# One hybrid recurrent and convolutional mixer layer with a gated feed-forward network

A Trainium2 kernel in Tile, and a series of changes to it. Each change is traced through the code, then its result is given.

Weights stream from HBM through `raw` tiles. Each fp32 block is split into a high and a low `F32R` part, and three matmuls per product (high-high, high-low, low-high) accumulate in PSUM. The mixer walks `PROG` and adds its output into `x1`; `ffn` then walks `FG`: plain groups ("p"), groups that form each 2 by 2 block product from the seven products in `PROD` ("s"), and a plain tail ("t") over the last four hidden tiles. Hidden tiles go to the DRAM tiles `hd`, `done_d` sums the down projection in three rounds into the DRAM tiles `xa` and `xb`, and `load_xp` brings the sums back for the tail and the final norm. Pools give each tag a fixed number of slots, and the framework derives semaphores from the recorded accesses of SBUF, PSUM and DRAM tiles.

## The inputs

The reference program's inputs, by name, type and shape:

~~~text
x_prompt: float32 [1, 512, 2048]
x_sample: float32 [8, 8, 2048]
state_lru_h: float32 [1, 8, 1536]
state_lru_conv: float32 [1, 8, 3, 1536]
state_sconv: float32 [1, 8, 2, 1024]
state_ffn_conv: float32 [1, 8, 2, 6144]
meta_tokens: float32 [16, 2048]
g_mix: float32 [1, 2048]
w_in: float32 [1, 2048, 6144]
conv_a_w: float32 [1, 4, 1536]
conv_a_b: float32 [1, 1536]
w_gate_a: float32 [1, 12, 128, 128]
b_gate_a: float32 [1, 1536]
w_gate_x: float32 [1, 12, 128, 128]
b_gate_x: float32 [1, 1536]
lru_lambda: float32 [1, 1536]
conv_b_w: float32 [1, 3, 1024]
g_out_a: float32 [1, 1536]
g_out_b: float32 [1, 1024]
w_o: float32 [1, 2560, 2048]
g_ffn: float32 [1, 2048]
w_up: float32 [1, 2048, 12288]
conv_f_w: float32 [1, 3, 6144]
conv_f_b: float32 [1, 6144]
w_down: float32 [1, 6144, 2048]
g_final: float32 [2048]
~~~

## The kernel

This version passes the check below. Parts that the changes do not touch are left out, as marked.

~~~python
from contextlib import ExitStack
import concourse.bass as bass
import concourse.tile as tile
from concourse import mybir
from concourse._compat import with_exitstack
F32 = mybir.dt.float32
F32R = mybir.dt.float32r
AF = mybir.ActivationFunctionType
ALU = mybir.AluOpType
P = 128
EPS = 1e-6
NM, NP, DB, DS = 16, 512, 8, 8
T = NM + NP + DB * DS
TP = NM + NP
KD = 16
NA, NB, NF = 12, 8, 48
NFA = 32
T0 = 12
URGENT = 130
NWARM = 8
AHEAD = 5
T1 = 16
NTM = T - T0
NTF = T - T1
_CSTS = [("g_mix", KD), ("lam", NA), ("caw", NA * 4), ("cab", NA), ("bga", NA), ("bgx", NA),
         ("cbw", NB * 3), ("go", NA + NB), ("gf", KD), ("cfw", NF * 3), ("cfb", NF),
         ("gz", KD), ("sh", NA * 8), ("src", NA * 24), ("ssc", NB * 16)]
CO = {}
# ... lines 29 to 32 left out
NCST = _o
NC1 = CO["sh"][0]
SO = {}
# ... lines 36 to 39 left out
NST = _o
WAIT_F = 8
WAIT_A, WAIT_B = 27, 18
SEQ = ["A", "B", "A", "A", "B"] * 4
OCH = [4, 3, 4, 4, 2, 3]
FIRST = 3
GATE_AT = (9, 11)
PARTS = [(0, 304), (304, 576)]
CUT = [(0, a, a + 9, 22) for a in (4, 5, 6, 7, 8, 8, 9, 9)]
NSL = 9
NWB = 4
NRAW = 3
TAILW = (4, 5, 0, 1)
NPL = 4
NTL = 4
H1, H2 = NTM // 2, NTF // 2
def program():
    prog = []
    blocks = []
    na = nb = 0
    for s in SEQ:
        if s == "A":
            blocks.append(("A", na))
            na += 1
        else:
            blocks.append(("B", nb))
            nb += 1
    def ft_steps(job, col, src):
        return [((src, k, col), job, k, k == KD - 1) for k in range(KD)]
    def mixer_jobs(b):
        kind, n = b
        if kind == "A":
            return [ft_steps(("xa", n), n, "w_in"), ft_steps(("ga", n), NA + n, "w_in")]
        return [ft_steps((nm, n), 2 * NA + o + n, "w_in")
                for nm, o in (("gc", NB), ("vb", 2 * NB), ("gb", 0))]
    def gate_steps(n):
        return [(("w_gate_a", n, 0), ("gr", n), 0, True), (("w_gate_x", n, 0), ("gi", n), 0, True)]
    def interleave(jobs):
        out = []
        for k in range(KD):
            for j in jobs:
                out.append(j[k])
        return out
    bounds = []
    e = 0
    for c in OCH:
        bounds.append((e, e + c))
        e += c
    nxt = 0
    def ochunk(c):
        a, z = bounds[c]
        out = []
        for f in range(KD):
            for j in range(a, z):
                kind, n = blocks[j]
                row = n if kind == "A" else NA + n
                out.append((("w_o", row, f), ("o", c, f), j, j == z - 1, j == a))
        return out
    todo = []
    for b in blocks:
        js = mixer_jobs(b)
        for j in js:
            todo.append(("ft", j))
        if b[0] == "A":
            todo.append(("g", gate_steps(b[1])))
        todo.append(("end", None))
    head = [t for t in todo if t[0] == "ft"][:FIRST]
    prog += interleave([t[1] for t in head])
    owed = []
    def put(steps):
        for n, t in enumerate(steps):
            prog.append(t)
            if owed and n in GATE_AT:
                prog.append(owed.pop(0))
    i = 0
    for kind, t in todo:
# ... lines 116 to 120 left out
        else:
            while nxt < len(OCH) - 2 and bounds[nxt][1] <= i:
                put(ochunk(nxt))
                nxt += 1
            i += 1
    while nxt < len(OCH):
        put(ochunk(nxt))
        nxt += 1
    return prog
PROG = program()
SPL = 4
RAW = 2 * SPL
GROUPS = [list(range(i, min(i + SPL, len(PROG)))) for i in range(0, len(PROG), SPL)]
POOLQ = range(20, len(GROUPS), 3)
NU = -(-len(GROUPS) // 2)
def ffn_groups():
    gs = []
    for r in range(NPL // 2):
        cols = [(0, 1), (NF, NF + 1)][r]
        for k0 in range(0, KD, 4):
            gs.append(("p", (r, k0), [("w_up", k, c) for k in range(k0, k0 + 4) for c in cols]))
    units = []
    for m in range(NPL // 4, NF // 2):
        for nm, o in (("f", 0), ("v", NF)):
            units += [((nm, m), k, "w_up", o + 2 * m) for k in range(KD // 2)]
    for s in range(3):
        for p in range(KD // 2):
            units += [(("d", s, p), k, "w_down", 2 * p) for k in range(CUT[p][s], CUT[p][s + 1])]
    for i in range(0, len(units), 2):
        two = units[i:i + 2]
        gs.append(("s", [u[:2] for u in two],
                   [(src, 2 * k + kk, f + ff) for kk, ff in ((1, 1), (0, 0), (1, 0), (0, 1))
                    for _, k, src, f in two]))
    for f in range(0, KD, 2):
        gs.append(("t", f, [("w_down", NF - NTL + j, ff) for ff in (f, f + 1) for j in range(NTL)]))
    return gs
FG = ffn_groups()
PROD = {"P1": (0, 2), "P2": (1, 0), "R7": (2, 3), "R4": (3, 6), "Q3": (4, 1), "P6": (5, 5),
        "P5": (6, 4)}
BANKS = (("P6",), ("P2", "Q3"), ("P1", "R7"), ("P5", "R4"))
def ffn(ctx, tc, xstack, one, dram, x1, rstd, ones, epst, warm, cv, wf, sfc, out, fst):
    nc = tc.nc
    V, A, G = nc.vector, nc.scalar, nc.gpsimd
    M, AD, SU = ALU.mult, ALU.add, ALU.subtract
    def tt(o, a, b, op, e=None):
        return (e or V).tensor_tensor(out=o, in0=a, in1=b, op=op)
    def stt(o, a, s, b, op0, op1):
        V.scalar_tensor_tensor(out=o, in0=a, scalar=s, in1=b, op0=op0, op1=op1)
    def act(o, a, f, **k):
        A.activation(out=o, in_=a, func=f, **k)
    def smp(t, o, per):
        return t[:, o:o + DB * per].rearrange("p (b s) -> p b s", b=DB)
    def smp2(t, o, per):
        return t[:, :, o:o + DB * per].rearrange("p g (b s) -> p g b s", b=DB)
    urgent = lambda: tc.high_priority(offset=URGENT)
    pool = lambda n, b=1, **k: ctx.enter_context(
        tc.tile_pool(name=n, bufs=b, reuse_waits="tile", **k))
    xq_p = pool("xq")
    sl = pool("slots")
    raw_p = pool("fraw", NRAW)
    dbl = pool("dbl", 3, space=bass.MemoryType.PSUM)
    sgl = pool("sgl", 2, space=bass.MemoryType.PSUM)
    psd = lambda: dbl.tile([P, 2, 512], F32, tag="dbl", name="dbl")
    pss = lambda: sgl.tile([P, 512], F32, tag="sgl", name="sgl")
    MP = TP - T0
    CP = NTM
    raws, spls = {}, {}
    state = {"raw": 0, "spl": 0}
    tail = {}
    def load():
        q = state["raw"]
        t = raw_p.tile([P, 16, P], F32, tag="raw", name="raw")
        nc.sync.dma_start(out=t[:, 0:8], in_=wf[q])
        raws[q] = t
        state["raw"] += 1
    def prep():
        q, u = divmod(state["spl"], 2)
        while state["raw"] < min(q + NRAW, len(FG)):
            load()
        t = raws.pop(q) if u else raws[q]
        kind, i, _ = FG[q]
        if kind == "s":
            r = t.rearrange("p (s c) f -> p s (c f)", s=8)
            if u == 0:
                tt(r[:, 4:6], r[:, 2:4], r[:, 0:1].to_broadcast([P, 2, 2 * P]), AD)
                tt(r[:, 6], r[:, 5], r[:, 2], AD)
                tt(r[:, 7], r[:, 6], r[:, 1], AD)
            src, n = r[:, 1:8, u * P:u * P + P], 7
        else:
            src, n = t[:, 4 * u:4 * u + 4], 4
        if kind == "t":
            if u == 0:
                g = i // 2
                tag = TAILW[g // 2]
                if g % 2 == 0:
                    for c in "hl":
                        tail[c] = sl.tile([P, 16, P], F32R, tag=f"{c}{tag}", name="t" + c)
                tail[g] = [tail[c][:, 8 * (g % 2):8 * (g % 2) + 8] for c in "hl"]
                hi, lo = tail[g]
                act(hi, t[:, 0:8], AF.Copy)
                tt(lo, t[:, 0:8], hi.bitcast(F32), SU)
            spls[q, u] = None
        else:
            hi = w_p.tile([P, n, P], F32R, tag="wh", name="wh")
            lo = w_p.tile([P, n, P], F32R, tag="wl", name="wl")
            act(hi, src, AF.Copy)
            tt(lo, src, hi.bitcast(F32), SU)
            spls[q, u] = hi, lo
        state["spl"] += 1
    def weights(q, ahead=NWB - 1):
        with tc.high_priority(offset=100):
            while state["spl"] <= min(2 * q + ahead, 2 * len(FG) - 1):
                prep()
        return spls.pop((q, 0)), spls.pop((q, 1))
    xd = [dram.tile([P, 2, NTM], F32, name=f"xd{p}") for p in range(KD // 2)]
    xa = [dram.tile([P, 4, H2], F32, name=f"xa{p}") for p in range(KD // 2)]
    xb = [dram.tile([P, 4, H2], F32, name=f"xb{p}") for p in range(KD // 2)]
    hd = [dram.tile([P, 2, NTF], F32, name=f"hd{m}") for m in range(NF // 2)]
    qa = xq_p.tile([P, 2, NTM], F32, tag="sb", name="qa")
    qb = xq_p.tile([P, 2, NTM], F32, tag="xt", name="qb")
    wq = [qa[:, 0], qa[:, 1], qb[:, 0], qb[:, 1]]
    ssq = wq[0]
    ph, pl = {}, {}
    for k in range(KD):
        kp, o = divmod(k, 2)
        if o == 0:
            ph[kp] = sl.tile([P, 2, NTM], F32R, tag=f"h{kp}", name="ph")
            pl[kp] = sl.tile([P, 2, NTM], F32R, tag=f"l{kp}", name="pl")
        v = x1[k][:, T0:T]
        act(ph[kp][:, o], v, AF.Copy, scale=cv("gf", k))
        stt(pl[kp][:, o], v, cv("gf", k), ph[kp][:, o].bitcast(F32), M, SU)
        sq = wq[1 + k % 3] if k else ssq
        act(sq, v, AF.Square)
        if k:
            tt(ssq, ssq, sq, AD, G)
        nc.gpsimd.dma_start(out=xd[kp][:, 1 - o], in_=v)
        nc.gpsimd.dma_start(out=xa[kp][:, 2 * o:2 * o + 2], in_=v[:, T1 - T0:])
    xstack.close()
    w_p = pool("fw", NWB)
    rp = pool("r", side="right")
    ip = pool("ri", 2, side="right")
    fa = rp.tile([P, NF, 18], F32, tag="st", name="fa")
    def norm(mm):
        with tc.issue_after(mm.ins):
            a = [pss(), pss()]
            for h in range(2):
                nc.tensor.matmul(a[h][:, 0:H1], ones, ssq[:, h * H1:(h + 1) * H1], start=True, stop=True)
        o = rp.tile([P, 2, 658], F32, tag="o", name="vn")
# ... lines 269 to 278 left out
    def forms(kp, j, sb, H):
        x = xq_p.tile([P, 4, H], F32, tag="xt", name="xt")
        tt(x[:, 0:2], sb[:, 3:4].to_broadcast([P, 2, H]), sb[:, 1:3], SU)
        tt(x[:, 2], sb[:, 2], x[:, 0], SU)
        tt(x[:, 3], sb[:, 0], x[:, 2], SU)
        if j < 8:
            t = [sl.tile([P, 7, H], F32R, tag=f"{c}{j}", name="f" + c) for c in "hl"]
            t = [(c[:, 0:3], c[:, 3:7]) for c in t]
        else:
            t = [(rp.tile([P, 3, H], F32R, tag=a, name="f" + c), rp.tile([P, 4, H], F32R, tag=z, name="f" + c))
                 for a, z, c in (("v", "o", "h"), ("st", "fb", "l"))]
        for i, s in ((0, sb[:, 0:3]), (1, x)):
            act(t[0][i], s, AF.Copy)
            tt(t[1][i], s, t[0][i].bitcast(F32), SU)
        fx[kp] = [[(c[0][:, i] if i < 3 else c[1][:, i - 3]) for i in range(7)] for c in t]
    def build_x(kp):
        xr = rp.tile([P, 2, NTM], F32, tag=("v", "e23")[kp % 2], name="xr")
        nc.gpsimd.dma_start(out=xr, in_=xd[kp])
        sb = xq_p.tile([P, 4, H1], F32, tag="sb", name="sb")
        s2 = sb.rearrange("p (o h) m -> p o (h m)", o=2)
        for o in range(2):
            stt(s2[:, o], xr[:, o], cv("gf", 2 * kp + 1 - o), rstd[:, 0:NTM], M, M)
        forms(kp, kp, sb, H1)
    sbs = {}
    def load_h(kp):
        tag = "e23" if kp in (1, 3) else "sb"
        sbs[kp] = (xq_p if tag == "sb" else rp).tile([P, 4, H2], F32, tag=tag, name="sb")
        nc.gpsimd.dma_start(out=sbs[kp], in_=hd[kp].rearrange("p g (h m) -> p (g h) m", h=2))
    def build_h(kp):
        forms(kp, kp % NSL, sbs.pop(kp), H2)
        nxt = kp + 2 if kp < 2 else kp + 1 if 3 <= kp < CUT[0][3] - 1 else None
        if nxt is not None:
            load_h(nxt)
    live = {}
    def conv(m, b):
        o = rp.tile([P, 2, 658], F32, tag="o", name="fo")
        act(smp2(b, CP, 10)[:, :, :, 2:10], smp2(b, MP, 8), AF.Copy)
        for g in (0, 1):
            n = 2 * m + g
            act(o[:, g, 0:656], b[:, g, 2:658], AF.Copy, scale=cv("cfw", 3 * n))
            for k in (1, 2):
                stt(o[:, g, 0:656], b[:, g, 2 + k:658 + k], cv("cfw", 3 * n + k), o[:, g, 0:656], M, AD)
        G.tensor_copy(out=fa[:, 2 * m:2 * m + 2, 0:2], in_=b[:, :, MP - 2:MP])
        G.tensor_copy(out=fa[:, 2 * m:2 * m + 2, 2:18].rearrange("p g (b s) -> p g b s", b=DB),
                      in_=smp2(b, MP, 8)[:, :, :, 6:8])
        for g in (0, 1):
            n = 2 * m + g
            act(b[:, g, 0:NP], o[:, g, 0:NP], AF.Gelu_apprx_tanh, bias=cv("cfb", n))
            act(smp(b[:, g], NP, 8), smp(o[:, g], CP - 2, 10)[:, :, 0:8], AF.Gelu_apprx_tanh,
                bias=cv("cfb", n))
        live["g", m] = b
    def gate_tile(m):
        b = rp.tile([P, 2, CP + 80], F32, tag="fb", name="fb")
        i = ip.tile([P, 2, 16], F32, tag="ia", name="ia")
        nc.gpsimd.dma_start(out=i, in_=sfc[:, 32 * m:32 * m + 32].rearrange("p (g c) -> p g c", g=2))
        G.tensor_copy(out=smp2(b, CP, 10)[:, :, :, 0:2], in_=i.rearrange("p g (b s) -> p g b s", b=DB))
        return b
    def hidden(m, v):
        b = live.pop(("g", m))
        c = v[:, :, T1 - T0:NTM]
        tt(c, c, b[:, :, 0:NTF], M)
        for g in range(2):
            nc.gpsimd.dma_start(out=hd[m][:, 1 - g], in_=c[:, g])
    def combine(t, ps):
        e = rp.tile([P, H1], F32, tag="e6", name="e6")
        s6, dq, dp, dr = ps
        for g in range(2):
            live["c", g] = t[:, g, 0:NTM].rearrange("p (h m) -> p h m", h=2)
        c11, c12 = (live["c", 0][:, h] for h in range(2))
        c21, c22 = (live["c", 1][:, h] for h in range(2))
        w = lambda d: d[:, :, 0:H1]
        n = t.shape[2]
        flat = t.rearrange("p g m -> p (g m)")
        off = flat[:, H1:H1 + 2 * (n - H1)].rearrange("p (g m) -> p g m", g=2)[:, :, 0:H1]
        with urgent():
            act(e, s6[:, 0:H1], AF.Copy)
            act(c11, dq[:, 0, 0:H1], AF.Copy)
            act(c22, dq[:, 1, 0:H1], AF.Copy)
            act(c12, dq[:, 1, 0:H1], AF.Copy, scale=-1.0)
            act(c21, dq[:, 0, 0:H1], AF.Copy, scale=-1.0)
            tt(off, w(dp), off, AD)
            tt(c11, dp[:, 0, 0:H1], c11, AD)
            tt(c22, dp[:, 1, 0:H1], c22, AD)
            tt(off, w(dr), off, AD)
            tt(off, off, e.unsqueeze(1).to_broadcast([P, 2, H1]), AD)
    def done_f(m, ps):
        b = gate_tile(m)
        combine(b, ps)
        conv(m, b)
    def done_v(m, ps):
        v = rp.tile([P, 2, NTM], F32, tag="v", name="v")
        combine(v, ps)
        hidden(m, v)
    def plain(t, pss_):
        with urgent():
            for g, p in enumerate(pss_):
                for h in range(2):
                    c = slice(h * H1, (h + 1) * H1)
                    tt(t[:, g, c], p[h], rstd[:, c], M)
    def plain_f(m, pss_):
        b = gate_tile(m)
        plain(b, pss_)
        conv(m, b)
    def plain_v(m, pss_):
        v = rp.tile([P, 2, NTM], F32, tag="v", name="v")
        plain(v, pss_)
        hidden(m, v)
    def done_d(s, p, ps):
        s6, dq, dp, dr = ps
        e6 = rp.tile([P, H2], F32, tag="e6", name="e6")
        e23 = rp.tile([P, 4, H2], F32, tag="e23", name="e23")
        e17 = rp.tile([P, 4, H2], F32, tag="e17", name="e17")
        w = lambda d: d[:, :, 0:H2]
        with urgent():
            act(e6, s6[:, 0:H2], AF.Copy)
            act(e23[:, 0:4:3], w(dq), AF.Copy)
            act(e23[:, 1], dq[:, 1, 0:H2], AF.Copy, scale=-1.0)
            act(e23[:, 2], dq[:, 0, 0:H2], AF.Copy, scale=-1.0)
            tt(e17[:, 1:3], w(dp), e6.unsqueeze(1).to_broadcast([P, 2, H2]), AD)
            act(e17[:, 0:4:3], w(dp), AF.Copy)
            tt(e17[:, 1:3], w(dr), e17[:, 1:3], AD)
        nc.gpsimd.dma_start(out=xa[p], in_=e23, accum_op=AD)
        if s:
            nc.gpsimd.dma_start(out=xb[p], in_=e17, accum_op=AD)
        else:
            nc.gpsimd.dma_start(out=xb[p], in_=e17)
    kh, kl = [], []
    def last_hidden():
        ts = []
        for c in range(NTL // 2):
            ts.append(xq_p.tile([P, 2, NTF], F32, tag=("sb", "xt")[c], name="kf"))
            nc.gpsimd.dma_start(out=ts[c], in_=hd[NF // 2 - NTL // 2 + c])
        for c, t in enumerate(ts):
            h = sl.tile([P, 2, NTF], F32R, tag=f"h{6 + c}", name="kh")
            l = sl.tile([P, 2, NTF], F32R, tag=f"l{6 + c}", name="kl")
            act(h, t, AF.Copy)
            tt(l, t, h.bitcast(F32), SU)
            for j in range(2):
                kh.append(h[:, 1 - j])
                kl.append(l[:, 1 - j])
    HPL = ((0, H1), (H1, H1))
    mm = None
    units = [u for g in FG if g[0] == "s" for u in g[1]]
    left = {}
    for j, k in units:
        left[j] = left.get(j, 0) + 1
    total = dict(left)
    lastc = ("v", NF // 2 - 1)
    lastu = {}
    for j, k in units:
# ... lines 429 to 435 left out
    due = {}
    for k in range(CUT[0][3]):
        u = (lastc, k) if k < 8 else lastu[k - NSL] if k >= NSL else (lastc, 7)
        before = jobs[jobs.index(first[k]) - 1]
        e = [j for j, kk in units].index(before)
        due.setdefault(max(units.index(u), e if k > 3 else 0), []).append(k)
    nunit = 0
    ps = None
    xp = {}
    def load_xp(p, pl_, tag):
        xp[p] = pl_.tile([P, 2, NTF], F32, tag=tag, name="xp")
        w = xp[p].rearrange("p f (h m) -> p (f h) m", h=2)
        nc.gpsimd.dma_start(out=w, in_=xa[p])
        nc.gpsimd.dma_start(out=w, in_=xb[p], accum_op=AD)
    def products(u, hi, lo, names, ps, H):
        nonlocal mm
        job, k = u
        b, c, nm = names
        o = ps[b][:, 0:H] if b == 0 else ps[b][:, c, 0:H]
        wi, xi = PROD[nm]
        l = hi[:, wi], lo[:, wi]
        r = fx[k][0][xi], fx[k][1][xi]
        for n, (a, z) in enumerate(((0, 0), (0, 1), (1, 0))):
            mm = nc.tensor.matmul(o, l[a], r[z], start=left[job] == total[job] and n == 0,
                                  stop=left[job] == 1 and n == 2)
    NAMES = [(b, c, nm) for b, names in enumerate(BANKS) for c, nm in enumerate(names)]
    pst = {}
    rounds = 0
    q = 0
    while FG[q][0] != "t":
        kind, i, _ = FG[q]
        halves = weights(q)
        if kind == "p":
            r, k0 = i
            if k0 == 0:
                d = psd()
                ps = [(d[:, 0, 0:H1], d[:, 1, 0:H1])]
                if r == 0:
                    d = psd()
                    ps.append((d[:, 0, 0:H1], d[:, 1, 0:H1]))
                else:
                    ps.append((pss()[:, 0:H1], pss()[:, 0:H1]))
            for k in range(k0, k0 + 4):
                hi, lo = halves[(k - k0) // 2]
                for j in range(2):
                    o = (k - k0) % 2 * 2 + j
                    rh, rl = ph[k // 2][:, k % 2], pl[k // 2][:, k % 2]
                    for n, (l, x) in enumerate(((hi, rh), (hi, rl), (lo, rh))):
                        for h, (c0, w) in enumerate(HPL):
                            mm = nc.tensor.matmul(ps[j][h], l[:, o], x[:, c0:c0 + w],
                                                  start=k == 0 and n == 0,
                                                  stop=k == KD - 1 and n == 2)
            if r == 0 and k0 == 4:
                norm(mm)
            if k0 + 4 == KD:
                (plain_v if r else plain_f)(0, ps)
            if r:
                for kp in (k0 // 2, k0 // 2 + 1):
                    build_x(kp)
        else:
            same = i[0][0] == i[1][0]
            H = H2 if i[0][0][0] == "d" else H1
            for us in ([i] if same else [[i[0]], [i[1]]]):
                job = us[0][0]
                if job not in pst:
                    pst[job] = (pss(), psd(), psd(), psd())
                    if job == lastc:
                        for k in (0, 1):
                            load_h(k)
                hold = left[job]
                for n in NAMES:
                    left[job] = hold
                    for u in us:
                        products(u, *halves[i.index(u)], n, pst[job], H)
                        left[job] -= 1
                if left[job] == 0:
                    {"f": done_f, "v": done_v, "d": done_d}[job[0]](*job[1:], pst.pop(job))
                    if job == lastc:
                        nc.gpsimd.dma_start(out=fst.rearrange("p (n c) -> p n c", c=18), in_=fa)
                for u in us:
                    for k in due.get(nunit, ()):
                        build_h(k)
                    nunit += 1
                if job == ("d", 2, 3) and left[job] == 0:
                    last_hidden()
                if job == ("d", 2, 5) and left[job] == 0:
                    for p, tag in enumerate(("o", "fb", "v")):
                        load_xp(p, rp, tag)
        q += 1
    for p, tag in ((3, "h2"), (4, "l2"), (5, "h3"), (6, "l3")):
        load_xp(p, sl, tag)
    load_xp(7, rp, "e23")
    sq_a = xq_p.tile([P, 3, 304], F32, tag="sb", name="sq_a")
    sq_b = xq_p.tile([P, 3, 304], F32, tag="xt", name="sq_b")
    sq_c = rp.tile([P, 2, 304], F32, tag="st", name="sq_c")
    rz2 = rp.tile([P, 2, 304], F32, tag="e17", name="rz2")
    SZ = [(sq_a[:, 0], sq_b[:, 0]), (sq_c[:, 0], sq_c[:, 1])]
    SQ = [sq_a[:, 1], sq_b[:, 1], sq_a[:, 2], sq_b[:, 2]]
    later = []
    def defer(n, fn):
        later.append([n, fn])
    POOLF = ((1, 3, 6, 8, 11, 13), (2, 5, 8, 11, 14))
    def done_t(f, half, ps):
        a, z = PARTS[half]
        n = z - a
        v = xp[f // 2][:, f % 2, a:z]
        with urgent():
            live["add"] = tt(v, ps[:, 0:n], v, AD)
        end = half == len(PARTS) - 1
        e = int(f % 2 == 1 and f < KD - 4)
        if f < 2:
            live["sz", e] = SZ[half][e]
            act(live["sz", e][:, 0:n], v, AF.Square)
            if half == 0 and f == 0:
                act(warm, live["sz", e][:, 0:1], AF.Sqrt)
        else:
            sq = SQ[f % 4]
            act(sq[:, 0:n], v, AF.Square)
            if end and f >= KD - 3:
                live["sz", f] = sq
                e = -1
        if f >= 2 and e >= 0:
            i = tt(live["sz", e][:, 0:n], live["sz", e][:, 0:n], sq[:, 0:n], AD, G if e else V)
            if e:
                live["sum"] = i
        if f in POOLF[end]:
            act(v, v, AF.Copy, scale=cv("gz", f))
        if f == KD - 1:
            sz = [live[k] for k in (("sz", 1), ("sz", 0), ("sz", 13), ("sz", 14), ("sz", 15)) if k in live]
            if end:
                final_norm(sz, a, n, end)
            else:
                defer(WAIT_F, lambda: final_norm(sz, a, n, end))
    def final_norm(sz, a, n, end):
        au = pss()
        for t in sz:
            nc.tensor.matmul(au[:, 0:n], ones, t[:, 0:n], start=t is sz[0], stop=t is sz[-1])
        rz = rz2[:, end, 0:n]
        act(rz, au[:, 0:n], AF.Sqrt, scale=1.0 / (KD * P), bias=epst)
        def inverse(c0, c1):
            V.reciprocal(out=rz[:, c0:c1], in_=rz[:, c0:c1])
        def two(g):
            for k in (2 * g, 2 * g + 1):
                vk = xp[g][:, k % 2, a:a + n]
                if k in POOLF[end]:
                    tt(vk, vk, rz, M, G)
                else:
                    stt(vk, vk, cv("gz", k), rz, M, M)
            nc.sync.dma_start(out=out[:, 2 * g:2 * g + 2, a:a + n], in_=xp[g][:, :, a:a + n])
        if end:
            inverse(0, n)
            for g in range(KD // 2):
                two(g)
        else:
            behind = lambda fn, *v: (lambda: after((live["add"], live["sum"]), fn, *v))
            defer(3, behind(inverse, 0, n // 2))
            defer(6, behind(inverse, n // 2, n))
            for g in range(KD // 2):
                defer(9 + 3 * g, behind(two, g))
    def after(i, fn, *v):
        with tc.issue_after(i[0].ins), tc.issue_after(i[1].ins):
            fn(*v)
    for half, (a, z) in enumerate(PARTS):
        for f in range(KD):
            if half == 0 and f % 2 == 0:
                weights(q + f // 2, 5)
            hi, lo = tail[f // 2]
            t = psd()[:, 0]
            for j in range(NTL):
                o = (f % 2) * NTL + j
                for k, (l, r) in enumerate(((hi, kh[j]), (hi, kl[j]), (lo, kh[j]))):
                    mm = nc.tensor.matmul(t[:, 0:z - a], l[:, o], r[:, a:z], start=j == 0 and k == 0,
                                          stop=j == NTL - 1 and k == 2)
                if j == NTL - 1:
                    done_t(f, half, t)
                due_ = [e for e in later if e[0] <= 0]
# ... lines 612 to 614 left out
                if due_:
                    with tc.issue_after(mm.ins):
                        for e in due_:
                            e[1]()
@with_exitstack
def step_kernel(ctx: ExitStack, tc: tile.TileContext, w: bass.AP, wf: bass.AP, x: bass.AP,
                cst: bass.AP, sfc: bass.AP,
                out: bass.AP, st: bass.AP, fst: bass.AP):
    nc = tc.nc
    pool = lambda n, b, **k: ctx.enter_context(tc.tile_pool(name=n, bufs=b, **k))
    one = pool("one", 1)
    dram = pool("dram", 1, space=bass.MemoryType.DRAM)
    xstack = ExitStack()
    x_p = xstack.enter_context(tc.tile_pool(name="x1", bufs=1, side="right"))
    mstack = ExitStack()
    mpool = lambda n, b, **k: mstack.enter_context(tc.tile_pool(name=n, bufs=b, **k))
# ... lines 631 to 638 left out
    C = one.tile([P, NC1], F32, name="C")
    C2 = mc.tile([P, NCST - NC1], F32, name="C2")
    S = mc.tile([P, NST], F32, name="S")
    def cs(n):
        o, wd = CO[n]
        return C[:, o:o + wd]
    def cv(n, i, per=1):
        o, _ = CO[n]
        t, o = (C, o) if o < NC1 else (C2, o - NC1)
        return t[:, o + i * per:o + (i + 1) * per]
    def ss(n, i, per):
        o, _ = SO[n]
        return S[:, o + i * per:o + (i + 1) * per]
    x1 = [x_p.tile([P, T], F32, name=f"x1_{k}") for k in range(KD)]
    ones = one.tile([P, P], F32, name="ones")
    ones_r = mc.tile([P, P], F32R, name="ones_r")
    epst = one.tile([P, 1], F32, name="epst")
    rstd = one.tile([P, T], F32, name="rstd")
    sp4 = mc.tile([P, NA], F32, name="sp4")
    xh, xl = [None] * KD, [None] * KD
    V, A, G = nc.vector, nc.scalar, nc.gpsimd
    def tt(o, a, b, op, e=None):
        return (e or V).tensor_tensor(out=o, in0=a, in1=b, op=op)
    def stt(o, a, s, b, op0, op1):
        V.scalar_tensor_tensor(out=o, in0=a, scalar=s, in1=b, op0=op0, op1=op1)
    def ts(o, a, s1, s2, op0, op1=None):
        if op1 is None:
            V.tensor_scalar(out=o, in0=a, scalar1=s1, scalar2=None, op0=op0)
        else:
            V.tensor_scalar(out=o, in0=a, scalar1=s1, scalar2=s2, op0=op0, op1=op1)
    def act(o, a, f, **k):
        A.activation(out=o, in_=a, func=f, **k)
    M, AD, SU = ALU.mult, ALU.add, ALU.subtract
    def smp(t, o, per):
        return t[:, o:o + DB * per].rearrange("p (b s) -> p b s", b=DB)
    def evac(o, a, b, op, early=False):
        if early:
            act(o, a, AF.Copy)
            tt(o, o, b, op)
        else:
            with tc.high_priority(offset=URGENT):
                return tt(o, a, b, op)
    raws, spls = {}, {}
    state = {"raw": 0, "spl": 0}
    def load_raw():
        u = state["raw"]
        t = raw_p.tile([P, RAW, P], F32, tag="raw", name="raw")
        if u < 4:
            for h in range(2):
                nc.sync.dma_start(out=t[:, SPL * h:SPL * h + SPL], in_=w[u, :, SPL * h:SPL * h + SPL])
        else:
            nc.sync.dma_start(out=t, in_=w[u])
        raws[u] = t
        state["raw"] += 1
    def split_next():
# ... lines 694 to 701 left out
        hi = spl_p.tile([P, SPL, P], F32R, tag="wh", name="wh")
        lo = spl_p.tile([P, SPL, P], F32R, tag="wl", name="wl")
# ... lines 704 to 710 left out
    def weight(i, ahead):
        q, o = divmod(i, SPL)
        while state["spl"] <= min(q + ahead, len(GROUPS) - 1):
            split_next()
        for p in [p for p in spls if p < q]:
            del spls[p]
        hi, lo = spls[q]
        return hi[:, o, :], lo[:, o, :]
    def load_x(k):
        nc.sync.dma_start(out=x1[k], in_=x[:, k, :])
    def split_x(k, c0, g):
        n = T - c0
        xh[k] = xs.tile([P, T], F32R, tag=f"xh{k}", name=f"xh{k}")
        xl[k] = xs.tile([P, T], F32R, tag=f"xl{k}", name=f"xl{k}")
        s = cv(g, k)
        act(xh[k][:, 0:n], x1[k][:, c0:T], AF.Copy, scale=s)
        stt(xl[k][:, 0:n], x1[k][:, c0:T], s, xh[k][:, 0:n].bitcast(F32), M, SU)
    ssq = {}
    def square_x(k, c0):
        n = T - c0
        e = int(k % 4 == 3 and c0 == 0)
        if k == 0 or (e and k == 3):
            ssq[e] = wk.tile([P, 620], F32, tag=("w9", "w6")[e], name="ssq", bufs=1)
            act(ssq[e][:, 0:n], x1[k][:, c0:T], AF.Square)
        else:
            sq = wk.tile([P, T], F32, tag="sq", name="sq", bufs=2)
            act(sq[:, 0:n], x1[k][:, c0:T], AF.Square)
            tt(ssq[e][:, 0:n], ssq[e][:, 0:n], sq[:, 0:n], AD, V if e else G)
        if e and k == KD - 1:
            tt(ssq[0][:, 0:n], ssq[0][:, 0:n], ssq[1][:, 0:n], AD)
    def col_sums(src, n):
        a = aux_p.tile([P, 2, 512], F32, tag="aux", name="aux")
        m = n // 2
        for h in range(2):
            nc.tensor.matmul(a[:, h, 0:m], ones, src[:, h * m:(h + 1) * m], start=True, stop=True)
        return a[:, :, 0:m]
    def row_norm(n):
        a = col_sums(ssq[0][:, 0:n], n)
        m = n // 2
        d = rstd[:, 0:n]
        v = wk.tile([P, T], F32, tag="sq", name="v", bufs=2)[:, 0:n]
        e = wk.tile([P, T], F32, tag="sq", name="e", bufs=2)[:, 0:n]
        ts(v.rearrange("p (h m) -> p h m", h=2), a, 1.0 / (KD * P), EPS, M, AD)
        V.reciprocal(out=d, in_=v)
        act(d, d, AF.Sqrt)
        tt(e, d, d, M)
        stt(e, e, -0.5, v, M, M)
        stt(d, e, 1.5, d, AD, M)
    def decay():
        sm = lambda n: mc.tile([P, NA], F32, tag=n, name=n)
# ... lines 761 to 786 left out
    def defer(n, fn):
        later.append([n, fn])
    def group_norm(y, j, g, wait):
        y = y[:, 0:NTM]
        m = NTM // 2
        sq = wk.tile([P, T], F32, tag="sq", name="sq", bufs=2)[:, 0:NTM]
        sh = wk.tile([P, 620], F32R, tag="w4", name="sh", bufs=1)[:, 0:NTM]
        sl = wk.tile([P, 620], F32R, tag="w5", name="sl", bufs=1)[:, 0:NTM]
# ... lines 795 to 797 left out
        def rest():
            a = aux_p.tile([P, 2, 512], F32, tag="aux", name="aux")
# ... lines 800 to 808 left out
            hi = ks_p.tile([P, NTM], F32R, tag="kh", name="kh")
            lo = ks_p.tile([P, NTM], F32R, tag="kl", name="kl")
# ... lines 811 to 814 left out
    XW = 3 + TP + DB * 11
    CW = TP + DB * 11
    def done_xa(n, ps):
        xg = wk.tile([P, 620], F32, tag="w0", name="xg", bufs=1)
# ... lines 819 to 825 left out
        xc = wk.tile([P, 620], F32, tag="w1", name="xc", bufs=1)
# ... lines 827 to 834 left out
        ch = wk.tile([P, 620], F32R, tag="w2", name="ch", bufs=1)
        cl = wk.tile([P, 620], F32R, tag="w3", name="cl", bufs=1)
# ... lines 837 to 839 left out
    def done_gr(n, ps):
        r = wk.tile([P, 620], F32, tag="w4", name="r", bufs=1)
        act(r[:, 0:CW].rearrange("p (h m) -> p h m", h=2), ps[:, :, 0:CW // 2], AF.Sigmoid,
            bias=cv("bga", n))
        act(r[:, 0:CW], r[:, 0:CW], AF.Tanh, scale=sp4[:, n:n + 1])
        live["t", n] = r
    def done_gi(n, ps):
        xc, _, _ = live.pop(("xc", n))
        t = live.pop(("t", n))[:, 0:CW]
        i = wk.tile([P, 620], F32, tag="w5", name="i", bufs=1)[:, 0:CW]
        act(i.rearrange("p (h m) -> p h m", h=2), ps[:, :, 0:CW // 2], AF.Sigmoid,
            bias=cv("bgx", n))
        q = wk.tile([P, 620], F32, tag="w6", name="q", bufs=1)[:, 0:CW]
# ... lines 853 to 873 left out
    def done_ga(n, ps):
        g = wk.tile([P, 620], F32, tag="w7", name="g", bufs=2)
        evac(g[:, 0:NTM].rearrange("p (h m) -> p h m", h=2), ps[:, :, 0:NTM // 2],
           rstd[:, T0:T].rearrange("p (h m) -> p h m", h=2), M, n == 0)
        act(g[:, 0:NTM], g[:, 0:NTM], AF.Gelu_apprx_tanh)
        live["g", n] = g
        finish_a(n)
    def finish_a(n):
        if ("h", n) not in live or ("g", n) not in live:
            return
        h, g = live.pop(("h", n)), live.pop(("g", n))
        m = TP - T0
        tt(g[:, 0:m], g[:, 0:m], h[:, T0:TP], M, G)
        tt(smp(g, m, 8), smp(g, m, 8), smp(h, TP, 11)[:, :, 3:11], M, G)
        group_norm(g, SEQI["A", n], n, WAIT_A if n else WAIT_A + 8)
    MP = TP - T0
    def done_gc(n, ps):
        c = wk.tile([P, 620], F32, tag="w8", name="c", bufs=1)
        evac(c[:, 0:MP].rearrange("p (h m) -> p h m", h=2), ps[:, :, 0:MP // 2],
           rstd[:, T0:TP].rearrange("p (h m) -> p h m", h=2), M, n == 0)
        evac(c[:, MP:NTM], ps[:, 1, MP // 2:MP // 2 + 64], rstd[:, TP:T], M, n == 0)
        tt(c[:, 0:NTM], c[:, 0:NTM], rstd[:, T0:T], M, G)
        live["c", n] = c
    def done_vb(n, ps):
        c = live.pop(("c", n))
        u = wk.tile([P, 620], F32, tag="w9", name="u", bufs=1)
# ... lines 900 to 915 left out
    def done_gb(n, ps):
        c = live.pop(("uc", n))
        y = wk.tile([P, 620], F32, tag="w7", name="y", bufs=2)
        evac(y[:, 0:NTM].rearrange("p (h m) -> p h m", h=2), ps[:, :, 0:NTM // 2],
           rstd[:, T0:T].rearrange("p (h m) -> p h m", h=2), M)
        tt(y[:, 0:MP], y[:, 0:MP], c[:, 0:MP], M)
        tt(smp(y, MP, 8), smp(y, MP, 8), smp(c, MP, 10)[:, :, 2:10], M)
        group_norm(y, SEQI["B", n], NA + n, WAIT_B)
    def done_o(c, f, ps):
        v = x1[f][:, T0:T].rearrange("p (h m) -> p h m", h=2)
        evac(v, ps[:, :, 0:NTM // 2], v, AD)
    SEQI = {}
# ... lines 928 to 931 left out
    def spans(job):
        nm = job[0]
        if nm == "xa":
            return [(0, 264), (264, 328)]
        if nm in ("ga", "gb"):
            return [(T0, 290), (T0 + 290, 290)]
        if nm in ("gc", "vb"):
            return [(T0, 258), (T0 + 258, 322)]
        if nm in ("gr", "gi"):
            return [(0, 308), (308, 308)]
        return [(0, 290), (290, 290)]
# ... lines 943 to 945 left out
    warm = one.tile([P, 1], F32, name="warm")
# ... lines 947 to 956 left out
    wz = wk.tile([P, 512], F32R, tag="w1", name="wz", bufs=1)
    zz = wk.tile([P, 512], F32, tag="w0", name="zz", bufs=1)
    G.memset(zz, 0.0)
    V.tensor_copy(out=wz, in_=zz)
    wa = aux_p.tile([P, 2, 512], F32, tag="aux", name="aux")
# ... lines 962 to 966 left out
    for i, step in enumerate(PROG):
# ... lines 968 to 995 left out
        if job not in psum:
            if nm in ("gr", "gi"):
                psum[job] = aux_p.tile([P, 2, 512], F32, tag="aux", name="aux")
            else:
                psum[job] = ps_p.tile([P, 2, 512], F32, tag="ps", name="ps")
# ... lines 1001 to 1020 left out
def _tiles(a):
    r, c = a.shape
    return a.reshape(r // P, P, c // P, P)
def _fm(a, per):
    import numpy as np
    a = np.asarray(a).reshape(per, -1, P)
    return a.transpose(2, 1, 0).reshape(P, -1)
def kernel(**inputs):
# ... lines 1029 to 1031 left out
    I = {k: np.asarray(v) for k, v in inputs.items()}
    src = {n: _tiles(I[n][0]) for n in ("w_in", "w_o", "w_up", "w_down")}
    gates = {n: I[n][0] for n in ("w_gate_a", "w_gate_x")}
    W = np.zeros((NU, P, RAW, P), np.float32)
# ... lines 1036 to 1039 left out
    WF = np.zeros((len(FG), P, 8, P), np.float32)
# ... lines 1041 to 1045 left out
    X = np.ascontiguousarray(tok.reshape(T, KD, P).transpose(2, 1, 0))
# ... lines 1047 to 1061 left out
    args = [nc.dram_tensor(n, a.shape, mybir.dt.from_np(a.dtype), kind="ExternalInput").ap()
            for n, a in arrays.items()]
    args.append(nc.dram_tensor("y", (P, KD, NTF), F32, kind="ExternalOutput").ap())
    args.append(nc.dram_tensor("st", (P, NST), F32, kind="ExternalOutput").ap())
    args.append(nc.dram_tensor("fst", (P, NF * 18), F32, kind="ExternalOutput").ap())
# ... lines 1067 to 1070 left out
    s = np.asarray(r.results[0]["st"])
    def state(a, tiles, per):
        a = a.reshape(P, tiles, 9, per).transpose(2, 3, 1, 0).reshape(9, per, tiles * P)
        return a[None, 0:1], a[None, 1:9]
# ... lines 1075 to 1083 left out
~~~

## The check

Each version is built for the chip and then run in the instruction-level simulator with its race detector on. The run must end, and the outputs must be finite and agree with the reference within bounds. A version can fail by a data race (a PSUM bank conflict among them), a semaphore race, a deadlock, NaN or inf, wrong values, a read of memory that it has not written, or a refusal by the build. The simulator fills memory that was never written with NaN and refuses most reads of bytes that still belong to an earlier tile. Tile gives a tile its slot at its first write; tiles of one tag take their slots in the order in which the code first writes them, while other ready work may be reordered; a deadlock over slots is found when the kernel is built.

## Change 1, to the kernel above

~~~diff
--- before.py
+++ after.py
@@ -16,7 +16,7 @@
 NA, NB, NF = 12, 8, 48
 NFA = 32
 T0 = 12
-URGENT = 130
+URGENT = 60
 NWARM = 8
 AHEAD = 5
 T1 = 16
@@ -47,8 +47,7 @@
 PARTS = [(0, 304), (304, 576)]
 CUT = [(0, a, a + 9, 22) for a in (4, 5, 6, 7, 8, 8, 9, 9)]
 NSL = 9
-NWB = 4
-NRAW = 3
+NWB = 5
 TAILW = (4, 5, 0, 1)
 NPL = 4
 NTL = 4
@@ -177,7 +176,7 @@
         tc.tile_pool(name=n, bufs=b, reuse_waits="tile", **k))
     xq_p = pool("xq")
     sl = pool("slots")
-    raw_p = pool("fraw", NRAW)
+    raw_p = pool("fraw", 2)
     dbl = pool("dbl", 3, space=bass.MemoryType.PSUM)
     sgl = pool("sgl", 2, space=bass.MemoryType.PSUM)
     psd = lambda: dbl.tile([P, 2, 512], F32, tag="dbl", name="dbl")
@@ -195,7 +194,7 @@
         state["raw"] += 1
     def prep():
         q, u = divmod(state["spl"], 2)
-        while state["raw"] < min(q + NRAW, len(FG)):
+        while state["raw"] < min(q + 2, len(FG)):
             load()
         t = raws.pop(q) if u else raws[q]
         kind, i, _ = FG[q]
@@ -299,16 +298,11 @@
         for o in range(2):
             stt(s2[:, o], xr[:, o], cv("gf", 2 * kp + 1 - o), rstd[:, 0:NTM], M, M)
         forms(kp, kp, sb, H1)
-    sbs = {}
-    def load_h(kp):
+    def build_h(kp):
         tag = "e23" if kp in (1, 3) else "sb"
-        sbs[kp] = (xq_p if tag == "sb" else rp).tile([P, 4, H2], F32, tag=tag, name="sb")
-        nc.gpsimd.dma_start(out=sbs[kp], in_=hd[kp].rearrange("p g (h m) -> p (g h) m", h=2))
-    def build_h(kp):
-        forms(kp, kp % NSL, sbs.pop(kp), H2)
-        nxt = kp + 2 if kp < 2 else kp + 1 if 3 <= kp < CUT[0][3] - 1 else None
-        if nxt is not None:
-            load_h(nxt)
+        sb = (xq_p if tag == "sb" else rp).tile([P, 4, H2], F32, tag=tag, name="sb")
+        nc.gpsimd.dma_start(out=sb, in_=hd[kp].rearrange("p g (h m) -> p (g h) m", h=2))
+        forms(kp, kp % NSL, sb, H2)
     live = {}
     def conv(m, b):
         o = rp.tile([P, 2, 658], F32, tag="o", name="fo")
@@ -387,35 +381,26 @@
         s6, dq, dp, dr = ps
         e6 = rp.tile([P, H2], F32, tag="e6", name="e6")
         e23 = rp.tile([P, 4, H2], F32, tag="e23", name="e23")
-        e17 = rp.tile([P, 4, H2], F32, tag="e17", name="e17")
+        e17 = rp.tile([P, 2, H2], F32, tag="e17", name="e17")
+        e54 = rp.tile([P, 2, H2], F32, tag="e54", name="e54")
         w = lambda d: d[:, :, 0:H2]
         with urgent():
             act(e6, s6[:, 0:H2], AF.Copy)
             act(e23[:, 0:4:3], w(dq), AF.Copy)
             act(e23[:, 1], dq[:, 1, 0:H2], AF.Copy, scale=-1.0)
             act(e23[:, 2], dq[:, 0, 0:H2], AF.Copy, scale=-1.0)
-            tt(e17[:, 1:3], w(dp), e6.unsqueeze(1).to_broadcast([P, 2, H2]), AD)
-            act(e17[:, 0:4:3], w(dp), AF.Copy)
-            tt(e17[:, 1:3], w(dr), e17[:, 1:3], AD)
-        nc.gpsimd.dma_start(out=xa[p], in_=e23, accum_op=AD)
-        if s:
-            nc.gpsimd.dma_start(out=xb[p], in_=e17, accum_op=AD)
-        else:
-            nc.gpsimd.dma_start(out=xb[p], in_=e17)
-    kh, kl = [], []
-    def last_hidden():
-        ts = []
-        for c in range(NTL // 2):
-            ts.append(xq_p.tile([P, 2, NTF], F32, tag=("sb", "xt")[c], name="kf"))
-            nc.gpsimd.dma_start(out=ts[c], in_=hd[NF // 2 - NTL // 2 + c])
-        for c, t in enumerate(ts):
-            h = sl.tile([P, 2, NTF], F32R, tag=f"h{6 + c}", name="kh")
-            l = sl.tile([P, 2, NTF], F32R, tag=f"l{6 + c}", name="kl")
-            act(h, t, AF.Copy)
-            tt(l, t, h.bitcast(F32), SU)
-            for j in range(2):
-                kh.append(h[:, 1 - j])
-                kl.append(l[:, 1 - j])
+            act(e17, w(dp), AF.Copy)
+            act(e54, w(dr), AF.Copy)
+        add = lambda o, i: nc.gpsimd.dma_start(out=o, in_=i, accum_op=AD)
+        add(xa[p][:, 1:3], e6.unsqueeze(1).to_broadcast([P, 2, H2]))
+        for i in range(2):
+            o, x = xb[p][:, 2 * i:2 * i + 2], e17[:, i:i + 1].to_broadcast([P, 2, H2])
+            if s:
+                add(o, x)
+            else:
+                nc.gpsimd.dma_start(out=o, in_=x)
+        add(xa[p], e23)
+        add(xb[p][:, 1:3], e54)
     HPL = ((0, H1), (H1, H1))
     mm = None
     units = [u for g in FG if g[0] == "s" for u in g[1]]
@@ -499,9 +484,6 @@
                 job = us[0][0]
                 if job not in pst:
                     pst[job] = (pss(), psd(), psd(), psd())
-                    if job == lastc:
-                        for k in (0, 1):
-                            load_h(k)
                 hold = left[job]
                 for n in NAMES:
                     left[job] = hold
@@ -516,19 +498,28 @@
                     for k in due.get(nunit, ()):
                         build_h(k)
                     nunit += 1
-                if job == ("d", 2, 3) and left[job] == 0:
-                    last_hidden()
                 if job == ("d", 2, 5) and left[job] == 0:
                     for p, tag in enumerate(("o", "fb", "v")):
                         load_xp(p, rp, tag)
         q += 1
     for p, tag in ((3, "h2"), (4, "l2"), (5, "h3"), (6, "l3")):
         load_xp(p, sl, tag)
+    kh, kl = [], []
+    for c in range(NTL // 2):
+        m = NF // 2 - NTL // 2 + c
+        t = xq_p.tile([P, 2, NTF], F32, tag=("sb", "xt")[c], name="kf")
+        nc.gpsimd.dma_start(out=t, in_=hd[m])
+        h = sl.tile([P, 2, NTF], F32R, tag=f"h{6 + c}", name="kh")
+        l = sl.tile([P, 2, NTF], F32R, tag=f"l{6 + c}", name="kl")
+        act(h, t, AF.Copy)
+        tt(l, t, h.bitcast(F32), SU)
+        for j in range(2):
+            kh.append(h[:, 1 - j])
+            kl.append(l[:, 1 - j])
     load_xp(7, rp, "e23")
     sq_a = xq_p.tile([P, 3, 304], F32, tag="sb", name="sq_a")
     sq_b = xq_p.tile([P, 3, 304], F32, tag="xt", name="sq_b")
     sq_c = rp.tile([P, 2, 304], F32, tag="st", name="sq_c")
-    rz2 = rp.tile([P, 2, 304], F32, tag="e17", name="rz2")
     SZ = [(sq_a[:, 0], sq_b[:, 0]), (sq_c[:, 0], sq_c[:, 1])]
     SQ = [sq_a[:, 1], sq_b[:, 1], sq_a[:, 2], sq_b[:, 2]]
     later = []
@@ -570,7 +561,7 @@
         au = pss()
         for t in sz:
             nc.tensor.matmul(au[:, 0:n], ones, t[:, 0:n], start=t is sz[0], stop=t is sz[-1])
-        rz = rz2[:, end, 0:n]
+        rz = rp.tile([P, 304], F32, tag=("e17", "e54")[end], name="rz")[:, 0:n]
         act(rz, au[:, 0:n], AF.Sqrt, scale=1.0 / (KD * P), bias=epst)
         def inverse(c0, c1):
             V.reciprocal(out=rz[:, c0:c1], in_=rz[:, c0:c1])
~~~

The change resizes the weight buffers, loads `hd` inside `build_h`, builds `kh` and `kl` after the main loop, gives each half its own `rz`, and makes `done_d` accumulate broadcast pieces by DMA. Two things are to be checked: whether the overlapping writes to `xa[p]` and `xb[p]` land in order and sum to the same products, and whether the `wh`, `wl`, `raw` and `e54` slots fit and free in time.

`xa[p]` takes `e6` (P6) on rows 1 and 2, then `e23`: P2, -Q3, -P2, Q3. `xb[p]` takes P1 on rows 0 and 1 and R7 on rows 2 and 3 from `e17`, then P5 and R4 on rows 1 and 2 from `e54`. At `s` equal to 0 the two plain copies fill all four rows before the add of `e54`. Both are tracked DRAM tiles, so overlapping DMAs are chained by semaphore, the wait that the Trainium skill's DMA page asks of accumulating DMAs; it also lets a source repeat. Row 1 of the two sums to P6 - Q3 + P1 + P5, as before the change.

`weights(q)` splits up to half 2q + 4, which takes the slots of half 2q - 1; that half's matmuls stand in group q - 1. `prep` loads group q + 1 over group q - 1, whose second half is already split. Per partition, `wh` and `wl` gain 2 × 3584 = 7168 bytes and `raw` gives up 8192. `e17` and `e54`, 2304 each, replace one slot of 4608. The slot for the next `e54` frees when the earlier `e54` has been added into its `xb[p]`, which needs nothing that comes later.

Verdict: it passes the check.

Result: the version passed the check.

## Change 2, on top of change 1

~~~diff
--- before.py
+++ after.py
@@ -431,7 +431,6 @@
         xp[p] = pl_.tile([P, 2, NTF], F32, tag=tag, name="xp")
         w = xp[p].rearrange("p f (h m) -> p (f h) m", h=2)
         nc.gpsimd.dma_start(out=w, in_=xa[p])
-        nc.gpsimd.dma_start(out=w, in_=xb[p], accum_op=AD)
     def products(u, hi, lo, names, ps, H):
         nonlocal mm
         job, k = u
~~~

The change removes from `load_xp` the accumulating DMA that adds `xb[p]` into `xp[p]`, leaving only the copy from `xa[p]`. Two things are to be checked: whether `xa[p]` alone holds every product that `done_d` contributes to the output, and whether the copy of `xa[p]` into `xp[p]` is ordered after the last accumulation into `xa[p]`.

`done_d` unpacks `s6, dq, dp, dr`, which by `BANKS` are P6, then (P2, Q3), (P1, R7) and (P5, R4). In the version it starts from, `e6` and `e23` go to `xa[p]`: P6 and both signs of P2 and Q3. `e17` is a copy of `dp` and `e54` a copy of `dr`, and their DMAs name `xb[p]`: P1 on rows 0 and 1, R7 on rows 2 and 3, P5 on row 1, R4 on row 2, in every round. So `xa[p]` holds the residual and three products of seven.

`load_xp` now fills `xp[p]` with the single copy from `xa[p]`, and `done_t` adds only the tail's matmuls to it. Row 0 should be residual + P2 + P1 and is residual + P2; row 1 lacks P1 and P5.

The copy itself is ordered. `xa[p]` is a tracked DRAM tile, and `load_xp` is called for `p` up to 2 after `("d", 2, 5)` and for the others after the loop, so all adds have landed. The loaded sums hold every add made to `xa[p]` but lack P1, R7, P5 and R4, and the output is wrong.

Verdict: it gives wrong values.

Result: the version gave wrong values.

~~~text
output 0 (1, 512, 2048): relative error 9.215e-01 (under 2e-2 is asked for); farthest at (0, 492, 73): -12.729900360107422 for 5.170427322387695
output 1 (8, 8, 2048): relative error 8.903e-01 (under 2e-2 is asked for); farthest at (7, 2, 295): -10.328690528869629 for 3.373753309249878
output 2 (1, 1, 1536): relative error 1.148e-06 (under 2e-2 is asked for); farthest at (0, 0, 1176): 0.11809024214744568 for 0.11808519065380096
output 3 (1, 1, 3, 1536): relative error 4.433e-07 (under 2e-2 is asked for); farthest at (0, 0, 2, 150): 2.4694926738739014 for 2.4694902896881104
output 4 (1, 1, 2, 1024): relative error 6.377e-07 (under 2e-2 is asked for); farthest at (0, 0, 0, 317): -4.890666484832764 for -4.8906707763671875
[cut]
~~~

## Change 3, to the kernel above

~~~diff
--- before.py
+++ after.py
@@ -49,7 +49,6 @@
 NSL = 9
 NWB = 4
 NRAW = 3
-TAILW = (4, 5, 0, 1)
 NPL = 4
 NTL = 4
 H1, H2 = NTM // 2, NTF // 2
@@ -211,11 +210,17 @@
         if kind == "t":
             if u == 0:
                 g = i // 2
-                tag = TAILW[g // 2]
-                if g % 2 == 0:
-                    for c in "hl":
-                        tail[c] = sl.tile([P, 16, P], F32R, tag=f"{c}{tag}", name="t" + c)
-                tail[g] = [tail[c][:, 8 * (g % 2):8 * (g % 2) + 8] for c in "hl"]
+                if g == 0:
+                    tail[g] = [xq_p.tile([P, 8, P], F32R, tag=c, name="t" + c) for c in ("sb", "xt")]
+                elif g == 7:
+                    t7 = sl.tile([P, 16, P], F32R, tag="l7", name="t7")
+                    tail[g] = [t7[:, 0:8], t7[:, 8:16]]
+                else:
+                    j, o = divmod(g + 1, 2)
+                    if o == 0:
+                        tail["h"], tail["l"] = (sl.tile([P, 16, P], F32R, tag=f"{c}{j}", name="t" + c)
+                                                for c in "hl")
+                    tail[g] = [tail[c][:, 8 * o:8 * o + 8] for c in "hl"]
                 hi, lo = tail[g]
                 act(hi, t[:, 0:8], AF.Copy)
                 tt(lo, t[:, 0:8], hi.bitcast(F32), SU)
@@ -385,32 +390,42 @@
         hidden(m, v)
     def done_d(s, p, ps):
         s6, dq, dp, dr = ps
-        e6 = rp.tile([P, H2], F32, tag="e6", name="e6")
-        e23 = rp.tile([P, 4, H2], F32, tag="e23", name="e23")
-        e17 = rp.tile([P, 4, H2], F32, tag="e17", name="e17")
         w = lambda d: d[:, :, 0:H2]
+        if s < 2 or p < 2:
+            e6 = rp.tile([P, H2], F32, tag="e6", name="e6")
+            e = rp.tile([P, 4, H2], F32, tag=("e17", "e23")[p % 2], name="e")
+            on, off = e[:, 0:4:3], e[:, 1:3]
+            with urgent():
+                act(e6, s6[:, 0:H2], AF.Copy)
+                act(on, w(dq), AF.Copy)
+                act(e[:, 1], dq[:, 1, 0:H2], AF.Copy, scale=-1.0)
+                act(e[:, 2], dq[:, 0, 0:H2], AF.Copy, scale=-1.0)
+                tt(off, w(dp), off, AD)
+                tt(on, w(dp), on, AD)
+                tt(off, w(dr), off, AD)
+                tt(off, off, e6.unsqueeze(1).to_broadcast([P, 2, H2]), AD)
+            nc.gpsimd.dma_start(out=xa[p], in_=e, accum_op=AD)
+            return
+        t = xp[p].rearrange("p f (h m) -> p (f h) m", h=2)
+        on, off = t[:, 0:4:3], t[:, 1:3]
         with urgent():
-            act(e6, s6[:, 0:H2], AF.Copy)
-            act(e23[:, 0:4:3], w(dq), AF.Copy)
-            act(e23[:, 1], dq[:, 1, 0:H2], AF.Copy, scale=-1.0)
-            act(e23[:, 2], dq[:, 0, 0:H2], AF.Copy, scale=-1.0)
-            tt(e17[:, 1:3], w(dp), e6.unsqueeze(1).to_broadcast([P, 2, H2]), AD)
-            act(e17[:, 0:4:3], w(dp), AF.Copy)
-            tt(e17[:, 1:3], w(dr), e17[:, 1:3], AD)
-        nc.gpsimd.dma_start(out=xa[p], in_=e23, accum_op=AD)
-        if s:
-            nc.gpsimd.dma_start(out=xb[p], in_=e17, accum_op=AD)
-        else:
-            nc.gpsimd.dma_start(out=xb[p], in_=e17)
+            tt(off, s6[:, 0:H2].unsqueeze(1).to_broadcast([P, 2, H2]), off, AD)
+            tt(on, w(dq), on, AD)
+            tt(t[:, 1], t[:, 1], dq[:, 1, 0:H2], SU)
+            tt(t[:, 2], t[:, 2], dq[:, 0, 0:H2], SU)
+            tt(on, w(dp), on, AD)
+            tt(off, w(dp), off, AD)
+            tt(off, w(dr), off, AD)
     kh, kl = [], []
+    kfs = []
+    def load_last():
+        for c in range(NTL // 2):
+            kfs.append(xq_p.tile([P, 2, NTF], F32, tag=("sb", "xt")[c], name="kf"))
+            nc.gpsimd.dma_start(out=kfs[c], in_=hd[NF // 2 - NTL // 2 + c])
     def last_hidden():
-        ts = []
-        for c in range(NTL // 2):
-            ts.append(xq_p.tile([P, 2, NTF], F32, tag=("sb", "xt")[c], name="kf"))
-            nc.gpsimd.dma_start(out=ts[c], in_=hd[NF // 2 - NTL // 2 + c])
-        for c, t in enumerate(ts):
-            h = sl.tile([P, 2, NTF], F32R, tag=f"h{6 + c}", name="kh")
-            l = sl.tile([P, 2, NTF], F32R, tag=f"l{6 + c}", name="kl")
+        for c, t in enumerate(kfs):
+            h = (sl, rp)[c].tile([P, 2, NTF], F32R, tag=("h7", "fb")[c], name="kh")
+            l = rp.tile([P, 2, NTF], F32R, tag=("o", "v")[c], name="kl")
             act(h, t, AF.Copy)
             tt(l, t, h.bitcast(F32), SU)
             for j in range(2):
@@ -446,7 +461,6 @@
         xp[p] = pl_.tile([P, 2, NTF], F32, tag=tag, name="xp")
         w = xp[p].rearrange("p f (h m) -> p (f h) m", h=2)
         nc.gpsimd.dma_start(out=w, in_=xa[p])
-        nc.gpsimd.dma_start(out=w, in_=xb[p], accum_op=AD)
     def products(u, hi, lo, names, ps, H):
         nonlocal mm
         job, k = u
@@ -516,21 +530,24 @@
                     for k in due.get(nunit, ()):
                         build_h(k)
                     nunit += 1
-                if job == ("d", 2, 3) and left[job] == 0:
-                    last_hidden()
-                if job == ("d", 2, 5) and left[job] == 0:
-                    for p, tag in enumerate(("o", "fb", "v")):
-                        load_xp(p, rp, tag)
+                if job[0] == "d" and job[1] == 2 and left[job] == 0:
+                    n = job[2]
+                    if n == 0:
+                        load_last()
+                    for p, tag in {0: ((2, "h4"), (3, "l4")), 1: ((4, "h5"), (5, "l5")),
+                                   2: ((6, "h6"), (7, "l6"))}.get(n, ()):
+                        load_xp(p, sl, tag)
+                    if n == 3:
+                        for p, tag in ((0, "e17"), (1, "e23")):
+                            load_xp(p, rp, tag)
+                    if n == 5:
+                        last_hidden()
         q += 1
-    for p, tag in ((3, "h2"), (4, "l2"), (5, "h3"), (6, "l3")):
-        load_xp(p, sl, tag)
-    load_xp(7, rp, "e23")
-    sq_a = xq_p.tile([P, 3, 304], F32, tag="sb", name="sq_a")
-    sq_b = xq_p.tile([P, 3, 304], F32, tag="xt", name="sq_b")
-    sq_c = rp.tile([P, 2, 304], F32, tag="st", name="sq_c")
-    rz2 = rp.tile([P, 2, 304], F32, tag="e17", name="rz2")
-    SZ = [(sq_a[:, 0], sq_b[:, 0]), (sq_c[:, 0], sq_c[:, 1])]
-    SQ = [sq_a[:, 1], sq_b[:, 1], sq_a[:, 2], sq_b[:, 2]]
+    sq_a = sl.tile([P, 6, 304], F32, tag="h0", name="sq_a")
+    sq_b = sl.tile([P, 4, 304], F32, tag="l0", name="sq_b")
+    SZ = [(sq_a[:, 0], sq_a[:, 1]), (sq_b[:, 0], sq_b[:, 1])]
+    SQ = [sq_a[:, 2 + n] for n in range(4)]
+    rz2 = sq_b[:, 2:4]
     later = []
     def defer(n, fn):
         later.append([n, fn])
~~~

The change sums every `done_d` product into `xa[p]` or, in the last round from the third pair on, directly into `xp[p]`, and gives the tail's tiles other tags. Two things are to be checked: whether each `xp[p]` is loaded before `done_d` adds to it and after earlier sums reach `xa[p]`, and whether each reused `sl`, `xq_p` and `rp` slot has had its last read.

`load_xp` runs for pairs 2 and 3 when `("d", 2, 0)` ends, 4 and 5 after `("d", 2, 1)`, 6 and 7 after `("d", 2, 2)`; the direct adds come in the later `done_d(2, p)`. The DMAs of rounds 0 and 1 into `xa[p]` stand earlier and the DRAM tile is tracked, so each copy follows them. Pairs 0 and 1 still add by DMA in round 2 and are loaded after `("d", 2, 3)`. Both branches form dq + dp on rows 0 and 3, and P6, the negated `dq`, `dp` and `dr` on rows 1 and 2.

By `CUT`, round 2 starts at k = 13, 14, 15, 16, 17, 17, 18, 18. With `kp % NSL`, slot 4 has its last read in pair 0, slot 5 in pair 1, slot 6 in pair 2, slot 7 in pair 3, and slot 8 (`v`, `o`, `st`, `fb`) in pair 5. Each new tile there is written after that pair. `kf` takes `sb` and `xt` after `("d", 2, 0)`, whose products already needed k = 21, the last form. Tail group 0 is split in the last "s" group, after `last_hidden` is issued; slots 0 to 3 get their tail tiles only after the loop.

Verdict: it passes the check.

Result: the version passed the check.

## Change 4, to the kernel above

~~~diff
--- before.py
+++ after.py
@@ -524,6 +524,18 @@
         q += 1
     for p, tag in ((3, "h2"), (4, "l2"), (5, "h3"), (6, "l3")):
         load_xp(p, sl, tag)
+    kh, kl = [], []
+    for c in range(NTL // 2):
+        m = NF // 2 - NTL // 2 + c
+        t = xq_p.tile([P, 2, NTF], F32, tag=("sb", "xt")[c], name="kf")
+        nc.gpsimd.dma_start(out=t, in_=hd[m])
+        h = sl.tile([P, 2, NTF], F32R, tag=f"h{6 + c}", name="kh")
+        l = sl.tile([P, 2, NTF], F32R, tag=f"l{6 + c}", name="kl")
+        act(h, t, AF.Copy)
+        tt(l, t, h.bitcast(F32), SU)
+        for j in range(2):
+            kh.append(h[:, 1 - j])
+            kl.append(l[:, 1 - j])
     load_xp(7, rp, "e23")
     sq_a = xq_p.tile([P, 3, 304], F32, tag="sb", name="sq_a")
     sq_b = xq_p.tile([P, 3, 304], F32, tag="xt", name="sq_b")
~~~

The change adds, after the main loop, a second block that rebinds `kh` and `kl`, reloads the last `hd` tiles, and splits them again under the same tags as `last_hidden`. Two things are to be checked: whether the new tiles under `h6`, `l6`, `h7`, `l7`, `sb` and `xt` can take their slots from the earlier ones, and whether the tail's matmuls read `kh` and `kl` entries that hold the right columns.

`sl` and `xq_p` have one slot per tag. `last_hidden` runs after `("d", 2, 3)`: its `kf` tiles are read by `act(h, t, AF.Copy)` and the `tt` that follows, `h` is read by that same `tt`, and `l` is only written. No tail matmul stands between that call and the new block. A release waits for a tile's recorded accesses, and these need nothing that comes later. The new DMA into `sb` therefore follows the old reads, the new `h6` follows the old `tt`, and the same holds for `xt`, `l6`, `h7` and `l7`. `sq_a` and `sq_b` take `sb` and `xt` after the new `kf` tiles have been split.

The assignment `kh, kl = [], []` stands in `ffn` itself, so the tail loop's `kh[j]` and `kl[j]` read the new lists of four. `m` is 22 and 23. `hidden` stores tile 2m + g in row `1 - g`, and the block appends `h[:, 1 - j]`, which gives tiles 44, 45, 46, 47. The tail's weight rows are `NF - NTL + j`, the same four. Both `hd` tiles were written by the last two `done_v` calls, and the reload is ordered behind them.

Verdict: it passes the check.

Result: the version passed the check.

## Change 5, on top of change 1

~~~diff
--- before.py
+++ after.py
@@ -520,6 +520,7 @@
     sq_a = xq_p.tile([P, 3, 304], F32, tag="sb", name="sq_a")
     sq_b = xq_p.tile([P, 3, 304], F32, tag="xt", name="sq_b")
     sq_c = rp.tile([P, 2, 304], F32, tag="st", name="sq_c")
+    rz2 = rp.tile([P, 2, 304], F32, tag="e17", name="rz2")
     SZ = [(sq_a[:, 0], sq_b[:, 0]), (sq_c[:, 0], sq_c[:, 1])]
     SQ = [sq_a[:, 1], sq_b[:, 1], sq_a[:, 2], sq_b[:, 2]]
     later = []
@@ -561,7 +562,7 @@
         au = pss()
         for t in sz:
             nc.tensor.matmul(au[:, 0:n], ones, t[:, 0:n], start=t is sz[0], stop=t is sz[-1])
-        rz = rp.tile([P, 304], F32, tag=("e17", "e54")[end], name="rz")[:, 0:n]
+        rz = rz2[:, end, 0:n]
         act(rz, au[:, 0:n], AF.Sqrt, scale=1.0 / (KD * P), bias=epst)
         def inverse(c0, c1):
             V.reciprocal(out=rz[:, c0:c1], in_=rz[:, c0:c1])
~~~

The change allocates one tile `rz2` under the tag `e17` before the tail, and has `final_norm` use a row of it per half instead of separate tiles under `e17` and `e54`. Two things are to be checked: whether `rp` has room for the size that `rz2` gives the `e17` slot, and whether the second half's write to `rz2` leaves the row that the first half still reads untouched.

`rz2` is [P, 2, 304] in fp32, 2432 bytes per partition, while the `e17` tile of `done_d` is [P, 2, 288], 2304. The slot takes the larger size, so `rp` grows by 128 bytes; `e54` keeps its 2304. Counted from the kernel printed at the top, `raw` holds 8192 bytes less and `wh` with `wl` 7168 more, and 2432 + 2304 stands where `e17` alone had 4608. The sum is 896 bytes below that kernel's, so the larger slot fits.

`final_norm` takes `rz2[:, end, 0:n]`. The first half has `n` = 304 and uses row 0, bytes 0 to 1215. The second has `n` = 272 and uses row 1, bytes 1216 to 2303. The second half's `act` and `V.reciprocal` write through its own `rz`, and the deferred `two` calls of the first half read through theirs, so the two ranges never meet in whatever order they run. The first write to `rz2` is the first half's `act`; the slot is released to it after the DMAs that read the last `e17` into `xb[7]`, which stand in the main loop and wait for nothing in the tail.

Verdict: it passes the check.

Result: the version passed the check.
